# Moving the first block's reciprocal-RMS row broadcast from the end of projection chunk 0 into chunk 1, with the matching ScalarE copy and VectorE evacuation

A Trainium2 kernel in raw Bass, reviewed for correctness before it was run.

## The reference

~~~python
import math
import jax, jax.numpy as jnp
from jax import lax
import numpy as np
D_MODEL = 1024
BATCH = 1
SEQ = 2048
DEPTH = 1
PLE_DIM = 256
RWKV_HEADS = 8
RWKV_HEAD_DIM = 64
RWKV_WIDTH = RWKV_HEADS * RWKV_HEAD_DIM
DECAY_LORA = 64
AAA_LORA = 64
MV_LORA = 32
GATE_LORA = 128
LNX_EPS = 64e-5
SWA_Q_HEADS = 8
SWA_KV_HEADS = 2
SWA_HEAD_DIM = 64
SWA_GROUP = SWA_Q_HEADS // SWA_KV_HEADS
SWA_WIDTH = SWA_Q_HEADS * SWA_HEAD_DIM
SWA_KV_WIDTH = SWA_KV_HEADS * SWA_HEAD_DIM
WINDOW = 128
BLOCK = 128
ATTN_SCALE = 1.0 / math.sqrt(SWA_HEAD_DIM)
REL_BUCKETS = 32
REL_MAX_DIST = 128
MIX_WIDTH = RWKV_WIDTH + SWA_WIDTH
D_FF = 4 * D_MODEL
NORM_EPS = 1e-6
RWKV_COLS = 3 * RWKV_WIDTH + DECAY_LORA + AAA_LORA + GATE_LORA
SWA_COLS = SWA_WIDTH + 2 * SWA_KV_WIDTH
IN_COLS = RWKV_COLS + SWA_COLS
kernel_name = "hymba_rwkv7_swa_sink_hybrid"
def rms_norm(x, g):
    xf = x.astype(jnp.float32)
    y = xf * lax.rsqrt(jnp.mean(xf * xf, axis=-1, keepdims=True) + NORM_EPS)
    return (y * g.astype(jnp.float32)).astype(x.dtype)
def token_shift(z, mu):
    prev = jnp.concatenate([jnp.zeros_like(z[:, :1]), z[:, :-1]], axis=1)
    return z + (prev - z) * mu
def t5_causal_bucket(dist):
    max_exact = REL_BUCKETS // 2
    n = jnp.maximum(dist, 0)
    nf = jnp.maximum(n, 1).astype(jnp.float32)
    large = max_exact + (jnp.log(nf / max_exact) / math.log(REL_MAX_DIST / max_exact)
                         * (REL_BUCKETS - max_exact)).astype(jnp.int32)
    large = jnp.minimum(large, REL_BUCKETS - 1)
    return jnp.where(n < max_exact, n, large)
def rwkv7_scan(r, decay, k, v, kk, a):
    def step(state, inp):
        r_t, w_t, k_t, v_t, kk_t, a_t = inp
        sa = jnp.einsum('bhvk,bhk->bhv', state, -kk_t)
        state = (state * w_t[:, :, None, :]
                 + sa[..., None] * (kk_t * a_t)[:, :, None, :]
                 + v_t[..., None] * k_t[:, :, None, :])
        y = jnp.einsum('bhvk,bhk->bhv', state, r_t)
        return state, y
    B, S, H, N = r.shape
    xs = tuple(jnp.swapaxes(t, 0, 1) for t in (r, decay, k, v, kk, a))
    s0 = jnp.zeros((B, H, N, N), jnp.float32)
    _, y = lax.scan(step, s0, xs)
    return jnp.swapaxes(y, 0, 1)
def swa_sink_attention(q, k, v, sinks, rel_bias):
    B, S = q.shape[0], q.shape[1]
    nb = S // BLOCK
    f32 = jnp.float32
    qb = q.astype(f32).reshape(B, nb, BLOCK, SWA_KV_HEADS, SWA_GROUP, SWA_HEAD_DIM)
    kb = k.astype(f32).reshape(B, nb, BLOCK, SWA_KV_HEADS, SWA_HEAD_DIM)
    vb = v.astype(f32).reshape(B, nb, BLOCK, SWA_KV_HEADS, SWA_HEAD_DIM)
    def with_prev(t):
        prev = jnp.concatenate([jnp.zeros_like(t[:, :1]), t[:, :-1]], axis=1)
        return jnp.concatenate([prev, t], axis=2)
    kw, vw = with_prev(kb), with_prev(vb)
    qi = jnp.arange(BLOCK)[:, None] + BLOCK
    ki = jnp.arange(2 * BLOCK)[None, :]
    dist = qi - ki
    blk = jnp.arange(nb)[:, None, None]
    valid = (dist >= 0) & (dist < WINDOW) & (blk * BLOCK + ki[None] - BLOCK >= 0)
    bias = rel_bias.astype(f32)[t5_causal_bucket(dist)]
    bias = jnp.transpose(bias, (2, 0, 1)).reshape(SWA_KV_HEADS, SWA_GROUP, BLOCK, 2 * BLOCK)
    logits = jnp.einsum('bnqhgd,bnkhd->bnhgqk', qb, kw) * ATTN_SCALE + bias
    logits = jnp.where(valid[None, :, None, None], logits, -jnp.inf)
    sink = sinks.astype(f32).reshape(SWA_KV_HEADS, SWA_GROUP)[None, None, :, :, None, None]
    m = jnp.maximum(jnp.max(logits, axis=-1, keepdims=True), sink)
    e = jnp.exp(logits - m)
    probs = e / (jnp.sum(e, axis=-1, keepdims=True) + jnp.exp(sink - m))
    out = jnp.einsum('bnhgqk,bnkhd->bnqhgd', probs, vw)
    return out.reshape(B, S, SWA_WIDTH).astype(q.dtype)
def setup_inputs(seed: int = 0) -> dict:
    key = jax.random.key(seed)
    ks = iter(jax.random.split(key, 40))
    f32 = jnp.float32
    def nrm(shape, scale):
        return jax.random.normal(next(ks), shape, f32) * scale
    def gain(shape):
        return 1.0 + nrm(shape, 0.05)
    L, Lm1 = DEPTH, DEPTH - 1
    return {
        "x": nrm((BATCH, SEQ, D_MODEL), 1.0),
        "p": nrm((DEPTH, BATCH, SEQ, PLE_DIM), 1.0),
        "norm_mix_g": gain((L, D_MODEL)),
        "w_in": nrm((L, D_MODEL, IN_COLS), D_MODEL ** -0.5),
        "mu_shift": jax.random.uniform(next(ks), (L, RWKV_COLS), f32),
        "w0": jax.random.uniform(next(ks), (L, RWKV_WIDTH), f32, -5.0, 0.0),
        "w_up": nrm((L, DECAY_LORA, RWKV_WIDTH), 0.1),
        "a0": nrm((L, RWKV_WIDTH), 0.1),
        "a_up": nrm((L, AAA_LORA, RWKV_WIDTH), 0.5 * AAA_LORA ** -0.5),
        "g_up": nrm((L, GATE_LORA, RWKV_WIDTH), GATE_LORA ** -0.5),
        "vres_down": nrm((Lm1, D_MODEL, MV_LORA), D_MODEL ** -0.5),
        "mu_vres": jax.random.uniform(next(ks), (Lm1, MV_LORA), f32),
        "v0": 1.0 + nrm((Lm1, RWKV_WIDTH), 0.1),
        "vres_up": nrm((Lm1, MV_LORA, RWKV_WIDTH), 0.5 * MV_LORA ** -0.5),
        "k_k": 0.85 + nrm((L, RWKV_WIDTH), 0.05),
        "k_a": 1.0 + nrm((L, RWKV_WIDTH), 0.05),
        "r_k": nrm((L, RWKV_HEADS, RWKV_HEAD_DIM), 0.1),
        "lnx_g": gain((L, RWKV_WIDTH)),
        "lnx_b": nrm((L, RWKV_WIDTH), 0.01),
        "sinks": nrm((L, SWA_Q_HEADS), 1.0),
        "rel_bias": nrm((REL_BUCKETS, SWA_Q_HEADS), 0.5),
        "w_out": nrm((L, MIX_WIDTH, D_MODEL), MIX_WIDTH ** -0.5),
        "norm_mlp_g": gain((L, D_MODEL)),
        "w_ff_up": nrm((L, D_MODEL, D_FF), D_MODEL ** -0.5),
        "w_ff_down": nrm((L, D_FF, D_MODEL), D_FF ** -0.5),
        "ple_proj": nrm((L, PLE_DIM, D_MODEL), PLE_DIM ** -0.5),
        "ple_norm_g": gain((L, D_MODEL)),
        "ple_gate": nrm((L, D_MODEL, D_MODEL), D_MODEL ** -0.5),
        "final_norm_g": gain((D_MODEL,)),
    }
def reference(x, p, norm_mix_g, w_in, mu_shift, w0, w_up, a0, a_up, g_up,
              vres_down, mu_vres, v0, vres_up, k_k, k_a, r_k, lnx_g, lnx_b,
              sinks, rel_bias, w_out, norm_mlp_g, w_ff_up, w_ff_down,
              ple_proj, ple_norm_g, ple_gate, final_norm_g):
    f32 = jnp.float32
    B, S = x.shape[0], x.shape[1]
    H, N = RWKV_HEADS, RWKV_HEAD_DIM
    v_first = None
    for i in range(DEPTH):
        h = rms_norm(x, norm_mix_g[i])
        w_cols = w_in[i]
        if i > 0:
            w_cols = jnp.concatenate([w_cols, vres_down[i - 1]], axis=1)
        z = h @ w_cols
        zs = token_shift(z[..., :RWKV_COLS].astype(f32), mu_shift[i].astype(f32))
        o = np.cumsum([RWKV_WIDTH, RWKV_WIDTH, RWKV_WIDTH, DECAY_LORA, AAA_LORA])
        r, k, v = zs[..., :o[0]], zs[..., o[0]:o[1]], zs[..., o[1]:o[2]]
        xw, xa, xg = zs[..., o[2]:o[3]], zs[..., o[3]:o[4]], zs[..., o[4]:]
        w = -jax.nn.softplus(-(w0[i].astype(f32) + jnp.tanh(xw) @ w_up[i].astype(f32))) - 0.5
        decay = jnp.exp(-jnp.exp(w))
        if i == 0:
            v_first = v
        else:
            zv = token_shift(z[..., IN_COLS:].astype(f32), mu_vres[i - 1].astype(f32))
            v = v + (v_first - v) * jax.nn.sigmoid(v0[i - 1].astype(f32) + zv @ vres_up[i - 1].astype(f32))
        a = jax.nn.sigmoid(a0[i].astype(f32) + xa @ a_up[i].astype(f32))
        g = jax.nn.sigmoid(xg) @ g_up[i].astype(f32)
        kk = (k * k_k[i].astype(f32)).reshape(B, S, H, N)
        kk = kk / jnp.maximum(jnp.linalg.norm(kk, axis=-1, keepdims=True), 1e-12)
        k = k * (1.0 + (a - 1.0) * k_a[i].astype(f32))
        rh, kh, vh = r.reshape(B, S, H, N), k.reshape(B, S, H, N), v.reshape(B, S, H, N)
        y = rwkv7_scan(rh, decay.reshape(B, S, H, N), kh, vh, kk, a.reshape(B, S, H, N))
        ym = jnp.mean(y, axis=-1, keepdims=True)
        yv = jnp.mean(jnp.square(y - ym), axis=-1, keepdims=True)
        y = ((y - ym) * lax.rsqrt(yv + LNX_EPS)).reshape(B, S, RWKV_WIDTH)
        y = (y * lnx_g[i].astype(f32) + lnx_b[i].astype(f32)).reshape(B, S, H, N)
        y = y + jnp.sum(rh * kh * r_k[i].astype(f32), axis=-1, keepdims=True) * vh
        rwkv_out = (y.reshape(B, S, RWKV_WIDTH) * g).astype(x.dtype)
        zq = z[..., RWKV_COLS:RWKV_COLS + SWA_WIDTH].reshape(B, S, SWA_Q_HEADS, SWA_HEAD_DIM)
        zk = z[..., RWKV_COLS + SWA_WIDTH:RWKV_COLS + SWA_WIDTH + SWA_KV_WIDTH].reshape(B, S, SWA_KV_HEADS, SWA_HEAD_DIM)
        zvv = z[..., RWKV_COLS + SWA_WIDTH + SWA_KV_WIDTH:IN_COLS].reshape(B, S, SWA_KV_HEADS, SWA_HEAD_DIM)
        swa_out = swa_sink_attention(zq, zk, zvv, sinks[i], rel_bias)
        x = x + jnp.concatenate([rwkv_out, swa_out], axis=-1) @ w_out[i]
        u = rms_norm(x, norm_mlp_g[i])
        x = x + jnp.square(jax.nn.relu(u @ w_ff_up[i])) @ w_ff_down[i]
        e = rms_norm(p[i] @ ple_proj[i], ple_norm_g[i])
        x = x + e * jax.nn.sigmoid(x @ ple_gate[i])
    return rms_norm(x, final_norm_g)
_drawn_inputs = setup_inputs
def setup_inputs(seed=0):
    import zlib
    import numpy as np
    out = dict(_drawn_inputs(seed))
    spreads = {}
    factors = {'w_up': 3.183,
     'a0': 3.799,
     'k_k': 14.715,
     'k_a': 2.73,
     'lnx_g': 3.455,
     'lnx_b': 30.276,
     'sinks': 8.0,
     'ple_norm_g': 3.36,
     'rel_bias': 3.228}
    for name, (base, spread) in spreads.items():
        noise = np.random.default_rng([zlib.crc32(name.encode()), seed]).standard_normal(out[name].shape)
        drawn = base * np.exp(spread * noise) if base else spread * noise
        out[name] = __import__('jax').numpy.asarray(drawn.astype(out[name].dtype))
    for name, factor in factors.items():
        out[name] = (out[name] * factor).astype(out[name].dtype)
    return out
~~~

## The kernel before

This version passed the check below.

Parts that the change does not touch are left out, as marked.

~~~python
from contextlib import ExitStack
import numpy as np
import concourse.bass as bass
from concourse import mybir
F32 = mybir.dt.float32
F32R = mybir.dt.float32r
ALU = mybir.AluOpType
ACT = mybir.ActivationFunctionType
AX = mybir.AxisListType
P = 128
SEQ, D, PLE, FF = 2048, 1024, 256, 4096
DK = D // P
TILES = SEQ // P
HEADS, HD = 8, 64
RW = HEADS * HD
PAIRS = RW // P
RWT = 14
ZT = 20
CH = 64
BUCKETS = 32
PADC = P
DECAY = float(np.exp(-0.5))
NEG = -1e30
NORM_EPS, LNX_EPS = 1e-6, 64e-5
EXT = 3 * P
HG, HGD = 4, FF // 4
TBK = 512
BLOCKS = SEQ // TBK
TPB = TBK // P
SUB = 32
LEVELS = 5
SEEN = P // SUB + 1
KEYS = SEEN * SUB
PV = {}
# ... lines 35 to 39 left out
NPV = _at
CC = {}
# ... lines 42 to 46 left out
NCC = _at
def shape_constants():
# ... lines 49 to 62 left out
    put("chunk_start", np.tile(np.arange(P) % CH != 0, (P, 1)))
# ... lines 64 to 104 left out
NORM_PE = upto("turn", 4)
NORM_DVE = [f"{s}{j}" for j in range(TPB) for s in ("inv", "xn")] + upto("lo", DK)
NORM_ACT = [f"{s}{j}" for j in range(TPB) for s in ("ss", "rms")] + upto("hi", DK)
FIRST_ACT = [f"{s}{j}" for j in range(2) for s in ("ss", "rms")] + upto("hi", DK) + [f"{s}{j}" for j in range(2, TPB) for s in ("ss", "rms")] + ["inv_row"]
FIRST_DVE = upto("lo", DK) + ["inv"] + upto("z", ZT)
PROJ_PE = upto("z", ZT)
PROJ_ACT = upto("copy", ZT)
PROJ_DVE = [f"{s}{f}" for f in range(RWT) for s in ("first", "diff", "zs", "keep")]
MIX_PE = (["lora", "gate", "norm", "beta", "alpha", "kappa"] + upto("score", 4) + ["bonus", "av", "att0", "mz0", "mz1", "att1",
           "mz2", "mz3", "mz4", "q", "b", "pv", "uw",
           "sa0", "grow0", "sa1", "grow1", "y", "out"])
MIX_ACT = ["tanh", "sig_g", "kk_sq", "sw", "av", "p_inc", "p_inv", "p_exc", "gate", "beta_t", "avt",
# ... lines 117 to 120 left out
MIX_DVE = (["kk_raw", "cum", "ascale", "kk_max", "kk_inv", "cumx", "kmod", "kka", "v_t", "alpha", "beta", "rk", "kappa", "ends", "rho", "alpha_t", "kappa_t"]
# ... lines 122 to 124 left out
MIX_STEPS = 26
# ... lines 126 to 130 left out
FIN_PE = (each("out", 2, 4) + upto("turn", DK)
# ... lines 132 to 137 left out
FIN_ACT = (upto("ss0_", 4) + upto("ss1_", 3) + upto("hi", 4) + ["ss1_3"] + [f"hi{k}" for k in range(4, DK)] + ["rms"]
# ... lines 139 to 141 left out
FIN_DVE = (each("out_add", 2, 4) + upto("lo", 4) + ["ss"] + [f"lo{k}" for k in range(4, DK)] + ["inv", "inv_sq"]
# ... lines 143 to 147 left out
END_ACT = upto("sum0_", 4) + ["sum1_0", "rms0"] + [f"{s}{j - (s == 'left')}" for j in range(1, 4) for s in ("sum1_", "rms", "left")] + ["left3"]
END_DVE = upto("gained", 4) + ["rest"] + [f"{s}{j}" for j in range(4) for s in ("inv", "right")]
LAST_ACT = upto("fss", 4) + upto("frms", 4)
LAST_DVE = [f"{s}{j}" for j in range(4) for s in ("finv", "fout")]
FIN_CHUNKS = 8 + HG * 16 + 2 + 8
PRODUCTS = ("P1", "P5", "P6", "P3", "P7", "P2", "P4")
INTO = {"P1": (0, 0), "P5": (1, 1), "P6": (0, 1), "P3": (0, 1), "P7": (1, 1), "P2": (0, 0), "P4": (1, 0)}
PIECES = 2 * len(PRODUCTS)
UP_ORDER = (0, 4, 1, 5, 2, 6, 3, 7)
adds_of = lambda g, p: [f"add{p}_{g}_{j}" for j in range(2)]
LAST_FIN_CHUNKS = 8 + HG * (8 + PIECES) + 2 + 8
LEAD, SLOTS = 2, 3
# ... lines 160 to 182 left out
FIN_PE_LAST = last_block(FIN_PE, "up0_0", "ple0_0", ff_pe)
FIN_ACT_LAST = last_block(FIN_ACT, "relu0_0", "e_copy0_0", ff_act)
FIN_DVE_LAST = last_block(FIN_DVE, "h_lo0_0", "x2_lo0", ff_dve)
BESIDE_PROJ = (4, 6, 6, 9, 9, 11, 13, 14, 15, 17, 19, 21, 22, 24, 25, 26, 27, 28, 30, 31, 32, 34, 35, 35, 37, 39, 39, 40, 40, 41, 42,
# ... lines 187 to 189 left out
BESIDE_FIN = (0, 2, 2, 3, 3, 6, 6, 8, 11, 13, 19, 23, 25, 27, 29, 30, 32, 33, 34, 35, 36, 37, 39, 39, 41, 41, 42, 42, 42, 46, 46,
# ... lines 191 to 217 left out
STAGES = {}
# ... lines 219 to 222 left out
def finish_layer(nc, x, p, mixT, out, params, consts, ple_g, final_g, w_out, w_up, w_down, w_ple, w_gate, first_block):
# ... lines 224 to 226 left out
    with ExitStack() as ctx:
        sb = lambda n, s, d=F32: ctx.enter_context(nc.sbuf_tensor(n, s, d))
        sem = lambda n: ctx.enter_context(nc.semaphore(n))
        ps = ctx.enter_context(nc.psum_tensor("ps", [P, 8, 512], F32))
# ... lines 231 to 341 left out
        CONSTS = 7
# ... lines 343 to 347 left out
        LAST_CHUNK = fin_chunk(BLOCKS - 1, LAST_FIN_CHUNKS - 1)
        FIRST_AHEAD = fin_chunk(BLOCKS - 1, 8)
        AFTER_AHEAD = fin_chunk(BLOCKS - 1, 8 + HG * (8 + PIECES))
# ... lines 351 to 403 left out
        with nc.Block() as block:
            @block.sync
            def _(sp):
# ... lines 407 to 461 left out
                def proj(b):
                    for f in range(ZT):
# ... lines 464 to 467 left out
                        sp.wait_ge(*(proj_dve.done(b, f"zs{f}") if f < RWT else z_copied(b, f)))
                        sp.dma_start(zT[f, :, PADC + b * TBK:PADC + (b + 1) * TBK], tmp[:, f % 2, :]).then_inc(z_stored[f % 2], 16)
                        if b == BLOCKS - 1 and f == 15:
                            load_h(0)
# ... lines 472 to 474 left out
                    if b == 0:
                        sp.wait_ge(set_up, 7)
                        load_qkv(0)
                        load_rw(0)
# ... lines 479 to 498 left out
                def fin(b):
# ... lines 500 to 504 left out
                    for i in range(8):
                        chunk()
                        yield
                        if i == 0:
                            if b:
                                sp.wait_ge(*fin_dve.done(b - 1, "x_add1_3"))
                            else:
                                sp.wait_ge(*normed(BLOCKS - 1, "xn3"))
                            sp.dma_start(xr[:, :, :], x[b * TBK:(b + 1) * TBK, :].rearrange("(j p) d -> p j d", p=P)).then_inc(x_in, 16)
                        if i == 5:
                            if b:
# ... lines 516 to 553 left out
                def load_gain(of):
                    sp.dma_start(gain, of.broadcast_to([P, D])).then_inc(gain_in, 16)
                def store_out(b):
                    for j in range(TPB):
                        if b < BLOCKS - 1:
                            sp.wait_ge(*last_dve.done(b, f"fout{j}"))
                        else:
                            sp.wait_ge(*end_act.done(0, f"left{j}"))
                            sp.wait_ge(*end_dve.done(0, f"right{j}"))
                        sp.dma_start(out[b * TBK + j * P:b * TBK + (j + 1) * P, :], e[:, j, :]).then_inc(out_stored, 16)
                whole_program(norm, proj, mix, fin)
                store_out(BLOCKS - 1)
                sp.wait_ge(out_stored, 16 * TPB * BLOCKS)
            @block.tensor
            def _(pe):
                T = nc.tensor
                used = 0
                def begin(n):
                    nonlocal used
                    assert used == n
                    used += 1
                    pe.wait_ge(w_lo_done, n + 1)
                    return slot_of(n)
                def norm_round(b, r):
                    if r == 0:
                        for j in range(TPB):
                            pe.wait_ge(*normed(b, f"xn{j}"))
                    else:
                        pe.wait_ge(*normed(b, f"lo{2 * r - 1}"))
                    for k in (2 * r, 2 * r + 1):
                        for j in range(TPB):
                            mm = T.transpose(ps[:, norm_bank(b, k), j * P:(j + 1) * P], e[:, j, k * P:(k + 1) * P], ident)
                    mm.then_inc(norm_pe.mark(f"turn{r}"), 1)
                def norm(b):
                    pe.wait_ge(ident_in, 16)
                    for j in range(TPB):
                        for _ in range(4 if j else 0):
                            T.matmul(ps[:, DK - 1, (TPB - 1) * P:], ident, ident, start=True, stop=True)
                        pe.wait_ge(x_tile_in[j], 16)
                        for k in range(DK):
                            mm = T.transpose(ps[:, norm_bank(b, k), j * P:(j + 1) * P], xr[:, j, k * P:(k + 1) * P], ident)
                            if j == TPB - 1 and k % 2:
                                mm.then_inc(norm_pe.mark(f"turn{k // 2}"), 1)
                    yield
                def proj(b):
                    hi, lo = hT[b % 2]
                    for f in range(ZT):
                        s = begin(proj_chunk(b, f))
                        if f == 0 and b:
                            pe.wait_ge(*normed(b, f"lo{DK - 1}"))
                        if b or f >= 2:
                            pe.wait_ge(*(z_copied(b, f - 2) if f >= 2 else z_copied(b - 1, ZT - 2 + f)))
                        if b == 0 and f == 1:
                            pe.wait_ge(ext_in, 32)
                            pe.wait_ge(relb_one, 1)
                            T.matmul(ps[0:HEADS, M0, 0:EXT], relb, oneh, start=True, stop=True).then_inc(ext_ps, 1)
                        dst = ps[:, f % 2, :]
                        for k in range(DK):
                            wh, wl = (w[:, s, k * P:(k + 1) * P] for w in (w_hi, w_lo))
                            if f == 0 and b == 0:
                                pe.wait_ge(*normed(b, f"lo{k}"))
                            mm = T.matmul(dst, wh, hi[:, k, :], start=(k == 0), stop=False)
                            if k == 0:
                                mm.then_inc(w_used, 1)
                            T.matmul(dst, wh, lo[:, k, :], start=False, stop=False)
                            mm = T.matmul(dst, wl, hi[:, k, :], start=False, stop=(k == DK - 1))
                            if k == 3:
                                yield
                        mm.then_inc(proj_pe.mark(f"z{f}"), 1)
                        if f == 0 and b == 0:
                            pe.wait_ge(*normed(0, "inv"))
                            for j in range(TPB):
                                o = T.transpose(ps[:, 2, j * P:(j + 1) * P], stat[:, 0, j:j + 1].broadcast_to([P, P]), ident)
                            o.then_inc(first_row, 1)
                        yield
                        if b < BLOCKS - 1 and f in (10, 12, 14, 16):
                            norm_round(b + 1, f // 2 - 5)
                            yield
                def mix(t):
                    after = lambda marks, step: pe.wait_ge(*marks.done(t, step))
                    pair = lambda h: (h % 2, h // 2)
                    quad = lambda f, a: a * PAIRS + f
                    def scores(r):
                        for j in (2 * r, 2 * r + 1):
                            for i in range(P // SUB):
                                for kv in range(2):
                                    rows = half64(kv)
                                    mm = T.matmul(ps[sub32(i), M1 + kv, (j % 2) * KEYS:(j % 2 + 1) * KEYS], qT[rows, j, sub32(i)],
                                                  kT[rows, i * SUB:i * SUB + KEYS], start=True, stop=True)
                        mm.then_inc(mix_pe.mark(f"att{r}"), 1)
                    def probs_by_values():
                        for m in range(SEEN):
                            for i in range(P // SUB):
                                for kv in range(2):
                                    mm = T.matmul(ps[half64(kv), M0 + i, 0:P], v_win[sub32(i), m, half64(kv)],
                                                  pt[sub32(i), kv, :, m * SUB:(m + 1) * SUB], start=(m == 0), stop=(m == SEEN - 1))
                        mm.then_inc(mix_pe.mark("pv"), 1)
                    def tokens_major(name, bank, src):
# ... lines 652 to 654 left out
                    if t:
                        pe.wait_ge(*mix_dve.done(t - 1, "rw"))
                    else:
                        pe.wait_ge(ext_sb, 1)
                    yield
                    after(mix_act, "sig_g")
# ... lines 661 to 712 left out
                    mm.then_inc(mix_pe.mark("av"), 1)
                    pe.wait_ge(qkv_in, 16 * (2 + P // SUB) * (t + 1))
                    scores(0)
                    yield
# ... lines 717 to 767 left out
                    after(mix_dve, "wT")
                    pe.wait_ge(set_up, 7)
                    if t:
                        pe.wait_ge(*mix_dve.done(t - 1, "state1"))
                    for h in range(HEADS):
                        a, f = pair(h)
# ... lines 774 to 1002 left out
            def _(act):
                S = nc.scalar
# ... lines 1005 to 1019 left out
                def norm_sums(b, j):
# ... lines 1021 to 1024 left out
                    if b == 1:
                        act.wait_ge(first_row, 1)
                    S.activation(e[:, j, :], xr[:, j, :], ACT.Square, accum_out=stat[:, 0, j:j + 1]).then_inc(marks.mark(f"ss{j}"), 1)
                    act.wait_ge(*marks.done(n, f"ss{j}"))
                    S.activation(stat[:, 0, j:j + 1], stat[:, 0, j:j + 1], ACT.Sqrt, scale=1.0 / D, bias=eps[:, 0:1]).then_inc(
                        marks.mark(f"rms{j}"), 1)
                def norm_high(b, r):
# ... lines 1032 to 1039 left out
                def norm(b):
                    act.wait_ge(set_up, 2)
                    for j in range(2):
                        norm_sums(b, j)
# ... lines 1044 to 1054 left out
                    if f == 3:
                        act.wait_ge(row_st, 16)
                        act.dma_start(bass.AP(skew, EXT, [[P * EXT, HEADS], [EXT, SUB - 1], [1, EXT]]),
                                      bass.AP(skew, 0, [[P * EXT, HEADS], [0, SUB - 1], [1, EXT]])).then_inc(skew_st, 16)
                    if f == 12:
                        act.wait_ge(skew_st, 16)
                        for i in range(P // SUB):
                            act.dma_start(bias[sub32(i), :, :], bass.AP(skew, P - 1, [[EXT - 1, SUB], [P * EXT, HEADS], [1, KEYS]])).then_inc(bias_in, 16)
                def copy_z(b, f):
                    act.wait_ge(*proj_pe.done(b, f"z{f}"))
                    if f < RWT:
                        act.wait_ge(*(proj_dve.done(b, f"keep{f - 2}") if f >= 2 else proj_dve.done(b - 1, f"keep{RWT - 2 + f}")))
                        dst = zraw[:, f % 2, 1:TBK + 1]
                    else:
                        act.wait_ge(z_stored[f % 2], 16 * (b * (ZT // 2) + f // 2))
                        dst = tmp[:, f % 2, :]
                    S.activation(dst, ps[:, f % 2, :], ACT.Copy).then_inc(proj_act.mark(f"copy{f}"), 1)
                def proj(b):
                    for f in range(ZT):
                        high(proj_chunk(b, f) + 1)
                        yield
                        if b == 0 and f == 0:
                            for j in range(2, TPB):
                                norm_sums(0, j)
                            act.wait_ge(first_row, 1)
                            S.activation(row0, ps[:, 2, :], ACT.Copy).then_inc(first_act.mark("inv_row"), 1)
                        if b < BLOCKS - 1 and 3 <= f < 3 + TPB:
                            norm_sums(b + 1, f - 3)
                        if b:
                            copy_z(b, f)
                        if b == BLOCKS - 1 and f >= 18:
                            split_mix(0, 2 * (f - 18))
                            split_mix(0, 2 * (f - 18) + 1)
                        if b == 0:
                            bias_rows(f)
                            if f >= 4 and f - 4 < CONSTS:
                                dst, src = mix_consts[f - 4]
                                act.dma_start(dst, src, allow_slow_non_contiguous=True).then_inc(mix_in_c, 16)
                        yield
                        if b < BLOCKS - 1 and f in (10, 12, 14, 16):
                            norm_high(b + 1, f // 2 - 5)
                            yield
                def mix(t):
                    after = lambda marks, step: act.wait_ge(*marks.done(t, step))
                    if t == 0:
                        act.wait_ge(mix_in_c, 16 * CONSTS)
                        act.wait_ge(set_up, 7)
                    def exps(r):
                        after(mix_dve, f"gap{r}")
# ... lines 1104 to 1106 left out
                        S.activation(esink[:, :], gap[:, :], ACT.Exp).then_inc(mix_act.mark(f"esink{r}"), 1)
                    def copy(step, dst, src, made):
                        after(mix_pe, made)
                        S.activation(dst, src, ACT.Copy).then_inc(mix_act.mark(step), 1)
                    for step in range(MIX_STEPS):
                        if step == 0:
                            act.wait_ge(rw_in, 16 * (t + 1))
                            S.activation(zs[0:HD, 12, :], zs[0:HD, 12, :], ACT.Tanh).then_inc(mix_act.mark("tanh"), 1)
                            S.activation(zs[:, 13, :], zs[:, 13, :], ACT.Sigmoid).then_inc(mix_act.mark("sig_g"), 1)
                            after(mix_dve, "kk_raw")
                            S.activation(work[:, T1, :], work[:, KK, :], ACT.Square).then_inc(mix_act.mark("kk_sq"), 1)
# ... lines 1118 to 1152 left out
                def fin(b):
# ... lines 1154 to 1160 left out
                    def sums(n, j):
                        done(fin_dve, f"out_add{n}_{j}")
                        if n or j:
                            done(fin_act, f"ss{(4 * n + j - 1) // 4}_{(j - 1) % 4}")
                        S.activation(tmp[:, 0, :], xr[:, j, n * 512:(n + 1) * 512], ACT.Square, accum_out=stat[:, 4 + n, j:j + 1]).then_inc(
                            fin_act.mark(f"ss{n}_{j}"), 1)
                    for i in range(8):
# ... lines 1168 to 1171 left out
                        if i in (4, 5):
                            if b == 0:
                                for s in range(2):
                                    act.wait_ge(z_stored[s], 16 * (ZT // 2) * BLOCKS)
                            for j in (2 * i - 8, 2 * i - 7):
                                sums(0, j)
# ... lines 1178 to 1190 left out
                    done(fin_dve, "ss")
                    S.activation(stat[:, 5, :], stat[:, 4, :], ACT.Sqrt, scale=1.0 / D, bias=eps[:, 0:1]).then_inc(fin_act.mark("rms"), 1)
                    def ff_last(g, s):
                        i = UP_ORDER[s]
# ... lines 1195 to 1261 left out
                    for i in range(8):
# ... lines 1263 to 1265 left out
                        if i == 0:
                            for j in range(4):
                                done(fin_act, f"ess{j - 1}" if j else "e_copy1_3")
                                S.activation(junk, e[:, j, :], ACT.Square, accum_out=stat[:, 2, j:j + 1]).then_inc(fin_act.mark(f"ess{j}"), 1)
                            for j in range(4):
                                done(fin_act, f"ess{j}")
                                S.activation(stat[:, 2, j:j + 1], stat[:, 2, j:j + 1], ACT.Sqrt, scale=1.0 / D, bias=eps[:, 0:1]).then_inc(
                                    fin_act.mark(f"erms{j}"), 1)
                        if b < BLOCKS - 1 and i in (4, 5):
# ... lines 1275 to 1279 left out
                        if i % 4 == 3:
                            n = i // 4
                            for j in range(4):
                                done(fin_pe, f"gate{n}_{j}")
                                if n or j >= 2:
                                    done(fin_dve, f"gmul{n if j >= 2 else n - 1}_{(j + 2) % 4}")
                                S.activation(tmp[:, j % 2, :], ps[:, j, :], ACT.Sigmoid).then_inc(fin_act.mark(f"sig{n}_{j}"), 1)
                        yield
                junk = tmp[:, :, :].rearrange("p a t -> p (a t)")
                def end_sum(j, n):
                    act.wait_ge(*fin_dve.done(BLOCKS - 1, f"x_add{n}_{j}"))
                    S.activation(end_junk[:, 4 * n + j, :], e[:, j, n * 512:(n + 1) * 512], ACT.Square,
                                 accum_out=stat[:, 3 + n, j:j + 1]).then_inc(end_act.mark(f"sum{n}_{j}"), 1)
                def end_left(j):
                    act.wait_ge(*end_dve.done(0, f"inv{j}"))
                    act.wait_ge(*end_dve.done(0, f"gained{j}"))
                    S.activation(e[:, j, 0:512], xr[:, j, 0:512], ACT.Copy, scale=stat[:, 3, j:j + 1]).then_inc(end_act.mark(f"left{j}"), 1)
                def last_sum(b, j, to):
                    act.wait_ge(*fin_dve.done(b, f"x_add1_{j}"))
                    S.activation(to, e[:, j, :], ACT.Square, accum_out=stat[:, 3, j:j + 1]).then_inc(last_act.mark(f"fss{j}"), 1)
                def last_rms(b, j):
                    act.wait_ge(*last_act.done(b, f"fss{j}"))
                    S.activation(stat[:, 3, j:j + 1], stat[:, 3, j:j + 1], ACT.Sqrt, scale=1.0 / D, bias=eps[:, 0:1]).then_inc(
                        last_act.mark(f"frms{j}"), 1)
                def last_sums(b, part):
# ... lines 1305 to 1318 left out
                mix_consts = ((ones[:, :], hrows), (sink[:, :], sinks.broadcast_to([P, HEADS])),
                              (lora[0:HD, :], w_lora), (lora[HD:P, :], a_lora), (gup[:, :], g_lora),
                              (ln[:, 0, :], lnx_g.rearrange("o (f p) -> p (o f)", p=P)), (ln[:, 1, :], lnx_b.rearrange("o (f p) -> p (o f)", p=P)))
                act.wait_ge(set_up, 1)
                S.activation(stat[:, 3, 0:1], eps[:, :], ACT.Sqrt)
                whole_program(norm, proj, mix, fin)
                for j in range(TPB):
                    end_sum(j, 1)
                    act.wait_ge(*end_act.done(0, f"sum1_{j}"))
                    act.wait_ge(*end_dve.done(0, "rest"))
                    S.activation(stat[:, 3, j:j + 1], stat[:, 4, j:j + 1], ACT.Sqrt, scale=1.0 / D, bias=stat[:, 5, j:j + 1]).then_inc(
                        end_act.mark(f"rms{j}"), 1)
                    if j:
# ... lines 1332 to 1334 left out
            def _(pool):
                for b in range(BLOCKS):
                    if b:
                        pool.wait_ge(*last_dve.done(b - 1, f"fout{TPB - 1}"))
                    else:
                        pool.wait_ge(*proj_dve.done(BLOCKS - 1, f"keep{RWT - 1}"))
                    blocks = p[b * TBK:(b + 1) * TBK, :].rearrange("(t i) (k a d) -> a i k t d", i=SUB, a=P // SUB, d=SUB)
                    for a in range(P // SUB):
# ... lines 1343 to 1350 left out
                def add_quarter(p, g, src):
                    pool.wait_ge(quarter_in[p], 16 * (g + 1))
                    pool.dma_start(quarters[:, of_sums[p], :, :], src, accum_op=ALU.add).then_inc(quarter_sum[p], 16)
                pool.wait_ge(h_in, 16 * BLOCKS)
                for g in range(HG):
# ... lines 1356 to 1370 left out
            def _(dve):
                V = nc.vector
                def low(n):
# ... lines 1374 to 1376 left out
                    s = slot_of(n)
                    V.tensor_tensor(of_low(s), raw_of(n), of_high(s).bitcast(F32), ALU.subtract).then_inc(w_lo_done, 1)
                def norm_scale(b, j):
                    dve.wait_ge(*norm_act.done(b - 1, f"rms{j}"))
                    V.reciprocal(stat[:, 0, j:j + 1], stat[:, 0, j:j + 1]).then_inc(norm_dve.mark(f"inv{j}"), 1)
                    dve.wait_ge(*normed(b, f"inv{j}"))
                    V.tensor_scalar(e[:, j, :], xr[:, j, :], stat[:, 0, j:j + 1], None, ALU.mult).then_inc(norm_dve.mark(f"xn{j}"), 1)
                def norm_low(b, r):
                    for k in (2 * r, 2 * r + 1):
                        dve.wait_ge(*(norm_act.done(b - 1, f"hi{k}") if b else first_act.done(0, f"hi{k}")))
                        V.scalar_tensor_tensor(hT[b % 2][1][:, k, :], ps[:, norm_bank(b, k), :], gain_of[0][:, k:k + 1],
                                               hT[b % 2][0][:, k, :].bitcast(F32), ALU.mult, ALU.subtract).then_inc(
                            (norm_dve if b else first_dve).mark(f"lo{k}"), 1)
                def split_mix(b, c):
                    dve.wait_ge(*h_act.done(b, f"hi{c}"))
                    part = slice(2 * c, 2 * c + 2)
                    V.tensor_tensor(h_lo[:, part, :], h_lo[:, part, :].bitcast(F32), h_hi[:, part, :].bitcast(F32),
                                    ALU.subtract).then_inc(h_dve.mark(f"lo{c}"), 1)
                def norm(b):
                    low(0)
                    dve.wait_ge(par_in, 16)
                    for r in range(4):
                        norm_low(b, r)
                    V.tensor_scalar(omka[:, :], col("k_a"), -1.0, 1.0, ALU.mult, ALU.add).then_inc(set_up, 1)
                    yield
                def proj(b):
                    for f in range(ZT):
                        low(proj_chunk(b, f) + 1)
                        yield
                        if b == 0 and f == 0:
                            dve.wait_ge(*first_act.done(0, f"rms{TPB - 1}"))
                            V.reciprocal(stat[:, 0, :], stat[:, 0, :]).then_inc(first_dve.mark("inv"), 1)
                            dve.wait_ge(*first_act.done(0, "inv_row"))
                        if b < BLOCKS - 1 and 3 <= f < 3 + TPB:
                            norm_scale(b + 1, f - 3)
                        if b == 0:
                            dve.wait_ge(*proj_pe.done(0, f"z{f}"))
                            if f < RWT:
                                if f >= 2:
                                    dve.wait_ge(*proj_dve.done(0, f"keep{f - 2}"))
                                dst = zraw[:, f % 2, 1:TBK + 1]
                            else:
                                dve.wait_ge(z_stored[f % 2], 16 * (f // 2))
                                dst = tmp[:, f % 2, :]
                            V.tensor_tensor(dst, ps[:, f % 2, :], row0, ALU.mult).then_inc(first_dve.mark(f"z{f}"), 1)
                        if f < RWT:
                            now, before = zraw[:, f % 2, 1:TBK + 1], zraw[:, f % 2, 0:TBK]
                            if b == 0 and f == 0:
                                dve.wait_ge(set_up, 3)
                            if f >= 2:
                                dve.wait_ge(*proj_dve.done(b, f"keep{f - 2}"))
                            elif b:
                                dve.wait_ge(*proj_dve.done(b - 1, f"keep{RWT - 2 + f}"))
                            V.tensor_copy(zraw[:, f % 2, 0:1], edge[:, f:f + 1]).then_inc(proj_dve.mark(f"first{f}"), 1)
                            dve.wait_ge(*z_copied(b, f))
                            dve.wait_ge(*proj_dve.done(b, f"first{f}"))
                            if b or f >= 2:
                                dve.wait_ge(z_stored[f % 2], 16 * (b * (ZT // 2) + f // 2))
                            V.tensor_tensor(tmp[:, f % 2, :], before, now, ALU.subtract).then_inc(proj_dve.mark(f"diff{f}"), 1)
                            dve.wait_ge(*proj_dve.done(b, f"diff{f}"))
                            V.scalar_tensor_tensor(tmp[:, f % 2, :], tmp[:, f % 2, :], col("mu")[:, f:f + 1], now, ALU.mult, ALU.add).then_inc(
                                proj_dve.mark(f"zs{f}"), 1)
                            V.tensor_copy(edge[:, f:f + 1], zraw[:, f % 2, TBK:TBK + 1]).then_inc(proj_dve.mark(f"keep{f}"), 1)
                        if b == BLOCKS - 1 and f >= 18:
                            split_mix(0, 2 * (f - 18))
                            split_mix(0, 2 * (f - 18) + 1)
                        yield
                        if b < BLOCKS - 1 and f in (10, 12, 14, 16):
                            norm_low(b + 1, f // 2 - 5)
                            yield
                def mix(t):
                    after = lambda marks, step: dve.wait_ge(*marks.done(t, step))
                    own = lambda step: dve.wait_ge(*mix_dve.done(t, step))
                    r, v = zs[:, 0:4, :], zs[:, 8:12, :]
                    if t == 0:
                        dve.wait_ge(mix_in_c, 16 * CONSTS)
                        dve.wait_ge(con_in, 16)
                        dve.wait_ge(bias_in, 16 * (P // SUB))
                        dve.wait_ge(set_up, 7)
                    def logits(n):
                        after(mix_pe, f"att{n}")
                        for kv in range(2):
                            hs = slice(4 * kv + 2 * n, 4 * kv + 2 * n + 2)
                            o = V.scalar_tensor_tensor(logit[:, 2 * kv:2 * kv + 2, :].rearrange("p h t -> p (h t)"), ps[:, M1 + kv, 0:2 * KEYS], HD ** -0.5,
                                                       bias[:, hs, :].rearrange("p h t -> p (h t)"), ALU.mult, ALU.add)
                        if t == 0:
                            o.then_inc(set_up, 1)
                            dve.wait_ge(set_up, 8 + n)
                            for i in range(P // SUB):
                                before = logit[sub32(i), :, 0:P - i * SUB]
# ... lines 1467 to 1475 left out
                        V.tensor_scalar(neg[:, :], top[:, :], -1.0, None, ALU.mult).then_inc(mix_dve.mark(f"neg{n}"), 1)
                        V.tensor_tensor(two(gap), of_round, two(top), ALU.subtract).then_inc(mix_dve.mark(f"gap{n}"), 1)
                    def probabilities(n):
                        after(mix_act, f"esink{n}")
                        V.tensor_tensor(den[:, :], den[:, :], esink[:, :], ALU.add).then_inc(mix_dve.mark(f"den{n}"), 1)
                        own(f"den{n}")
                        V.reciprocal(den[:, :], den[:, :]).then_inc(mix_dve.mark(f"inv{n}"), 1)
                        own(f"inv{n}")
                        V.tensor_tensor(logit, logit, over(den[:, :], KEYS), ALU.mult).then_inc(mix_dve.mark(f"probs{n}"), 1)
# ... lines 1485 to 1493 left out
                    def chunk_of_state(c):
                        after(mix_pe, f"grow{c}")
                        V.tensor_tensor(grow, ps[:, M0 + c, 0:PAIRS * HD].rearrange("p (f v) -> p f v", f=PAIRS), state[:, c, :, :],
                                        ALU.add).then_inc(mix_dve.mark(f"grow{c}"), 1)
                        own(f"grow{c}")
                        V.tensor_tensor(state[:, 1 - c, :, :], grow, ends[:, :, c:c + 1].broadcast_to([P, PAIRS, HD]), ALU.mult).then_inc(
                            mix_dve.mark(f"state{c}"), 1)
                    y3 = y.rearrange("p (h v) -> p h v", h=HEADS)
                    y_ps = ps[:, M2:M2 + 2, PAIRS * HD:].rearrange("p a (f v) -> p f a v", f=PAIRS)
                    k = zs[:, 4:8, :]
                    for step in range(MIX_STEPS):
                        if step == 0:
                            dve.wait_ge(rw_in, 16 * (t + 1))
                            V.tensor_tensor(four(KK), k, over(col("k_k"), P), ALU.mult).then_inc(mix_dve.mark("kk_raw"), 1)
                        if step == 2:
                            after(mix_act, "sw")
# ... lines 1510 to 1520 left out
                        if step == 3:
                            own("cum")
                            V.tensor_tensor(four(SW), four(CUM), four(SW), ALU.subtract).then_inc(mix_dve.mark("cumx"), 1)
                            own("ascale")
                            V.tensor_tensor(four(KM), k, four(KM), ALU.mult).then_inc(mix_dve.mark("kmod"), 1)
# ... lines 1526 to 1553 left out
                        if step == 7:
                            for n in range(4):
                                after(mix_pe, f"score{n}")
                                h0 = 4 * (n // 2) + n % 2
                                V.tensor_tensor(bm[:, h0:h0 + 3:2, :, :].rearrange("p h a t -> p h (a t)"),
                                                ps[:, M0 + n, :].rearrange("p (h x) -> p h x", h=2),
                                                cst("score_mask").unsqueeze(1).broadcast_to([P, 2, 4 * CH]), ALU.mult).then_inc(mix_dve.mark(f"mask{n}"), 1)
                        if step == 8:
                            own("mask3")
# ... lines 1563 to 1569 left out
                        if 8 <= step < 8 + LEVELS:
                            l = step - 8
                            if l:
                                after(mix_pe, f"mz{l - 1}")
                                V.tensor_tensor(xx[:, 1, :, :], ps[:, M0, ((l - 1) % 2) * 256:((l - 1) % 2) * 256 + 256].rearrange("p (q t) -> p q t", q=HEADS), xx[:, 1, :, :],
                                                ALU.add).then_inc(mix_dve.mark(f"z{l}"), 1)
                            own(f"z{l}" if l else "init")
                            V.tensor_tensor(xx[:, 0, :, :], xx[:, 1, :, :],
# ... lines 1578 to 1909 left out
def build(nc, t, out):
    zT = nc.dram_tensor("zT", [ZT, P, PADC + SEQ], F32, kind="Internal")
    mixT = nc.dram_tensor("mixT", [2 * PAIRS, P, SEQ], F32, kind="Internal")
    skew = nc.dram_tensor("skew", [HEADS * P * EXT + P], F32, kind="Internal")
    norm_and_project(nc, t["x"], t["w_in"], t["params"], t["consts"], zT, t["onehot"], t["rel_bias"], skew)
    with ExitStack() as ctx:
        first_block = (ctx.enter_context(nc.sbuf_tensor("wraw_f", [P, 2, 4, 512], F32)),
                       ctx.enter_context(nc.sbuf_tensor("stage_f", [P, 4, D], F32)),
                       [ctx.enter_context(nc.semaphore(f"raw_in{s}_f")) for s in range(2)],
                       ctx.enter_context(nc.semaphore("first_mix_in_f")))
# ... lines 1920 to 1923 left out
def kernel(**inputs):
# ... lines 1925 to 1928 left out
    t = {k[3:]: nc.dram_tensor(k, v.shape, mybir.dt.from_np(v.dtype), kind="ExternalInput").ap() for k, v in arrays.items()}
    out = nc.dram_tensor("out_y", (SEQ, D), F32, kind="ExternalOutput").ap()
# ... lines 1931 to 1934 left out
~~~

## The change

In block 0 the projection runs on unnormalised activations, and the result is scaled on the way out of PSUM by a row of reciprocal RMS values. TensorE builds that row by transposing a broadcast of `stat`, which made it wait for all the norm sums directly after chunk 0. The change places the transposes after the fourth k step of chunk 1, so TensorE can start chunk 1 while ScalarE and VectorE finish the statistics. ScalarE copies the row at `f == 1`, and VectorE evacuates chunk 0 and then chunk 1 there through a shared `take_z` helper.

~~~diff
--- before.py
+++ after.py
@@ -616,16 +616,16 @@
                             if k == 0:
                                 mm.then_inc(w_used, 1)
                             T.matmul(dst, wh, lo[:, k, :], start=False, stop=False)
                             mm = T.matmul(dst, wl, hi[:, k, :], start=False, stop=(k == DK - 1))
+                            if f == 1 and b == 0 and k == 3:
+                                pe.wait_ge(*normed(0, "inv"))
+                                for j in range(TPB):
+                                    o = T.transpose(ps[:, 2, j * P:(j + 1) * P], stat[:, 0, j:j + 1].broadcast_to([P, P]), ident)
+                                o.then_inc(first_row, 1)
                             if k == 3:
                                 yield
                         mm.then_inc(proj_pe.mark(f"z{f}"), 1)
-                        if f == 0 and b == 0:
-                            pe.wait_ge(*normed(0, "inv"))
-                            for j in range(TPB):
-                                o = T.transpose(ps[:, 2, j * P:(j + 1) * P], stat[:, 0, j:j + 1].broadcast_to([P, P]), ident)
-                            o.then_inc(first_row, 1)
                         yield
                         if b < BLOCKS - 1 and f in (10, 12, 14, 16):
                             norm_round(b + 1, f // 2 - 5)
                             yield
@@ -1075,8 +1075,9 @@
                         yield
                         if b == 0 and f == 0:
                             for j in range(2, TPB):
                                 norm_sums(0, j)
+                        if b == 0 and f == 1:
                             act.wait_ge(first_row, 1)
                             S.activation(row0, ps[:, 2, :], ACT.Copy).then_inc(first_act.mark("inv_row"), 1)
                         if b < BLOCKS - 1 and 3 <= f < 3 + TPB:
                             norm_sums(b + 1, f - 3)
@@ -1398,46 +1399,52 @@
                     for r in range(4):
                         norm_low(b, r)
                     V.tensor_scalar(omka[:, :], col("k_a"), -1.0, 1.0, ALU.mult, ALU.add).then_inc(set_up, 1)
                     yield
+                def take_z(b, f):
+                    if b == 0:
+                        dve.wait_ge(*proj_pe.done(0, f"z{f}"))
+                        if f < RWT:
+                            if f >= 2:
+                                dve.wait_ge(*proj_dve.done(0, f"keep{f - 2}"))
+                            dst = zraw[:, f % 2, 1:TBK + 1]
+                        else:
+                            dve.wait_ge(z_stored[f % 2], 16 * (f // 2))
+                            dst = tmp[:, f % 2, :]
+                        V.tensor_tensor(dst, ps[:, f % 2, :], row0, ALU.mult).then_inc(first_dve.mark(f"z{f}"), 1)
+                    if f < RWT:
+                        now, before = zraw[:, f % 2, 1:TBK + 1], zraw[:, f % 2, 0:TBK]
+                        if b == 0 and f == 0:
+                            dve.wait_ge(set_up, 3)
+                        if f >= 2:
+                            dve.wait_ge(*proj_dve.done(b, f"keep{f - 2}"))
+                        elif b:
+                            dve.wait_ge(*proj_dve.done(b - 1, f"keep{RWT - 2 + f}"))
+                        V.tensor_copy(zraw[:, f % 2, 0:1], edge[:, f:f + 1]).then_inc(proj_dve.mark(f"first{f}"), 1)
+                        dve.wait_ge(*z_copied(b, f))
+                        dve.wait_ge(*proj_dve.done(b, f"first{f}"))
+                        if b or f >= 2:
+                            dve.wait_ge(z_stored[f % 2], 16 * (b * (ZT // 2) + f // 2))
+                        V.tensor_tensor(tmp[:, f % 2, :], before, now, ALU.subtract).then_inc(proj_dve.mark(f"diff{f}"), 1)
+                        dve.wait_ge(*proj_dve.done(b, f"diff{f}"))
+                        V.scalar_tensor_tensor(tmp[:, f % 2, :], tmp[:, f % 2, :], col("mu")[:, f:f + 1], now, ALU.mult, ALU.add).then_inc(
+                            proj_dve.mark(f"zs{f}"), 1)
+                        V.tensor_copy(edge[:, f:f + 1], zraw[:, f % 2, TBK:TBK + 1]).then_inc(proj_dve.mark(f"keep{f}"), 1)
                 def proj(b):
                     for f in range(ZT):
                         low(proj_chunk(b, f) + 1)
                         yield
                         if b == 0 and f == 0:
                             dve.wait_ge(*first_act.done(0, f"rms{TPB - 1}"))
                             V.reciprocal(stat[:, 0, :], stat[:, 0, :]).then_inc(first_dve.mark("inv"), 1)
+                        if b == 0 and f == 1:
                             dve.wait_ge(*first_act.done(0, "inv_row"))
                         if b < BLOCKS - 1 and 3 <= f < 3 + TPB:
                             norm_scale(b + 1, f - 3)
-                        if b == 0:
-                            dve.wait_ge(*proj_pe.done(0, f"z{f}"))
-                            if f < RWT:
-                                if f >= 2:
-                                    dve.wait_ge(*proj_dve.done(0, f"keep{f - 2}"))
-                                dst = zraw[:, f % 2, 1:TBK + 1]
-                            else:
-                                dve.wait_ge(z_stored[f % 2], 16 * (f // 2))
-                                dst = tmp[:, f % 2, :]
-                            V.tensor_tensor(dst, ps[:, f % 2, :], row0, ALU.mult).then_inc(first_dve.mark(f"z{f}"), 1)
-                        if f < RWT:
-                            now, before = zraw[:, f % 2, 1:TBK + 1], zraw[:, f % 2, 0:TBK]
-                            if b == 0 and f == 0:
-                                dve.wait_ge(set_up, 3)
-                            if f >= 2:
-                                dve.wait_ge(*proj_dve.done(b, f"keep{f - 2}"))
-                            elif b:
-                                dve.wait_ge(*proj_dve.done(b - 1, f"keep{RWT - 2 + f}"))
-                            V.tensor_copy(zraw[:, f % 2, 0:1], edge[:, f:f + 1]).then_inc(proj_dve.mark(f"first{f}"), 1)
-                            dve.wait_ge(*z_copied(b, f))
-                            dve.wait_ge(*proj_dve.done(b, f"first{f}"))
-                            if b or f >= 2:
-                                dve.wait_ge(z_stored[f % 2], 16 * (b * (ZT // 2) + f // 2))
-                            V.tensor_tensor(tmp[:, f % 2, :], before, now, ALU.subtract).then_inc(proj_dve.mark(f"diff{f}"), 1)
-                            dve.wait_ge(*proj_dve.done(b, f"diff{f}"))
-                            V.scalar_tensor_tensor(tmp[:, f % 2, :], tmp[:, f % 2, :], col("mu")[:, f:f + 1], now, ALU.mult, ALU.add).then_inc(
-                                proj_dve.mark(f"zs{f}"), 1)
-                            V.tensor_copy(edge[:, f:f + 1], zraw[:, f % 2, TBK:TBK + 1]).then_inc(proj_dve.mark(f"keep{f}"), 1)
+                        if b == 0 and f == 1:
+                            take_z(0, 0)
+                        if b or f:
+                            take_z(b, f)
                         if b == BLOCKS - 1 and f >= 18:
                             split_mix(0, 2 * (f - 18))
                             split_mix(0, 2 * (f - 18) + 1)
                         yield
~~~

## The check

The check is the build for the chip, then a run in the instruction-level simulator with its race detector on. The run must end, and the outputs must be finite and agree with the reference within bounds. The ways it can end:

A. it passes
B. a data race: two accesses to the same memory (SBUF, PSUM or DRAM) that nothing orders, a PSUM bank conflict among them
C. a semaphore race: a wait that different increments can meet, or an increment or clear that is not ordered with a wait and can change what the wait sees
D. deadlock or hang: instructions wait on each other for ever, whether the build finds the cycle, the simulator stops, or the run times out
E. NaN or inf turns up in an output or on the way
F. wrong values: finite, but they differ from the reference by more than the check allows
G. a read of memory that was never written or still holds another tile's data, or an access out of bounds
H. the build refuses the kernel: no space, an operand or instruction that the hardware rules do not allow, or a check of the builder such as low-precision accumulation
I. the chip stops the program with an error

## The review, before the run

**Cross-engine cycle, the largest risk.** TensorE now waits inside chunk 1, so each thing that its wait needs must not come from later work.
- TensorE at `f == 1, k == 3` waits for `normed(0, "inv")`. VectorE issues that at `f == 0`, after `low(1)` and `rms3`. ScalarE makes `rms3` at `f == 0` through `norm_sums(0, j)`, and no longer waits for `first_row` there.
- ScalarE at `f == 1` runs `high(2)` and then waits for `first_row`. If `high(2)` needs `w_used`, chunk 1's increment comes at `k == 0`, before the new wait.
- VectorE at `f == 1` runs `low(2)`, waits for `inv_row`, then evacuates z0 and z1.
- TensorE at `f == 2` needs `w_lo_done >= 3`, which `low(2)` gives, and `z_copied(0, 0)`. Both come from VectorE's `f == 1`. There is no cycle.

**SP, the place of least trust.** SP waits for `zs0` at its `f == 0`, and `zs0` now comes after `low(2)`. Raw chunk 2 must therefore be issued before that wait. Likely loads run ahead of their use, so chunk 2 is issued before that wait. A lead of one would hang here: `high(2)` would wait for a load queued behind `zs0`. A chunk loaded after `zs0` is only later. Likewise the loads behind `ext_in` must not be issued by SP after `zs0`, since TensorE waits for `ext_in` before the transposes. Both sit in omitted lines, but set-up placement is the natural reading.

**PSUM bank 2.** Its block-0 norm contents were read by `hi2` and `lo2`, and chunk 0 waits for every `lo{k}`. ScalarE reads the row after `first_row`. The next writer is `norm_round(1, …)` from `f == 10`, which waits for `xn3`. VectorE issues that at `f == 6`, after its `inv_row` wait. The bias matmul at `f == 1` writes bank `M0`. Mix uses `M0 + n` for four n beside fin, whose gate products use banks 0 to 3, so `M0` is 4 and does not meet bank 2.

**Open accumulation group.** The transposes fall between `start` and `stop` of bank 1's group. The Trainium skill's PSUM page limits the clearing of written bits to the output's own bank and quadrants, so bank 1 keeps its partial sum. Mix work is already interleaved at the same `k == 3` yield. The transposes use `o`, so `mm` still carries `z1`.

**`stat[:, 0, :]`.** VectorE's reciprocal is ordered before the transposes by `inv`. Block 1's `norm_sums` overwrites `stat` at `f >= 3` only after `first_row`.

**`row0`.** ScalarE writes it once. Both `take_z(0, 0)` and `take_z(0, 1)` follow the `inv_row` wait. Later chunks are on the same queue.

**Bank reuse.** TensorE chunk 2 waits for z0 before bank 0, and chunk 3 waits for z1 before bank 1. Delaying z0 by a chunk cannot lose data.

**Mark order and counts.** `first_dve` still runs lo0–7, inv, z0, z1. `proj_dve` still runs first0, diff0, zs0, keep0, first1. `inv_row` remains the last `first_act` mark. `first_row` is raised once and waited for at 1.

**Trips.** In block 0, `f == 0` skips `take_z`, `f == 1` calls it for 0 and then 1, and later f call it once. For `b >= 1`, `if b or f` calls it on every f, f = 0 included. Every chunk is taken exactly once. Yield counts on the three changed engines are unchanged, so the static interleaving does not shift.

**`zraw`, `tmp`, `edge`.** Chunks 0 and 1 use different halves, and the old waits moved intact. The `set_up >= 3` wait is kept for chunk 0.

**Numerics and operands.** The same instructions act on the same operands; only their positions change.

Chances: A 0.87, B 0.03, C 0.01, D 0.06, E 0.005, F 0.01, G 0.005, H 0.01, I 0.00.

Forecast: A

## The result

The version passed the check. It also gave the right result on a Trainium2 chip.

## Which parts matter

Each of these was run through the same check:

- the change without its part at lines 620 to 620 (from `if k == 3:`) of the kernel before: deadlocked ("DeadlockException: Deadlock detected! / simulate(): machine quiescent with 42 timeline(s) still parked — deadlock: /   core 0 I-1777: parked on DeviceAcquire { device: Engine { engine: PE, component: WAIT_STAGE }, role: OTHER, parts: DeviceParts { mask: 65535, mode: 0 } }")
- the change without its part at lines 1412 to 1439 (from `if b == 0:`) of the kernel before: read memory that it had not written, or went out of bounds ("RuntimeError: Attempt to read data for sbuf tensor work (id: 35) accessed memory that's uninitialized")

## Why

**The row broadcast inside chunk 1.** TensorE reaches the new block at `f == 1`, `k == 3`. It waits there for `normed(0, "inv")`, which VectorE raises in its own trip `f == 0` after `rms3`. ScalarE makes `rms3` in its trip `f == 0`. In the printed lines neither engine needs anything from TensorE's chunk 1 to get that far, and the passing run confirms that the wait is met.

The run without the part at line 620 keeps the deletion of the old transposes and drops the new ones, so nothing executes `o.then_inc(first_row, 1)`. In code order:
- ScalarE at `f == 1` waits at `act.wait_ge(first_row, 1)`, and nothing raises that semaphore.
- VectorE at `f == 1` waits for `inv_row`, which ScalarE would raise just after that wait.
- TensorE at the top of `f == 2` waits for `z_copied(b, f - 2)`, that is z0, which VectorE would evacuate after its `inv_row` wait.

This reading fits the reported deadlock with a PE instruction parked. The message does not tie that instruction to a trip.

That run shows the broadcast is needed. It does not test its position. The latest safe place follows from the code: if the transposes stood in chunk 2 after the z0 wait, TensorE would wait first for z0 and only later raise `first_row`, on which z0 depends. That would be a cycle (not run).

**VectorE's delayed chunk 0.** The `inv_row` wait moved from `f == 0` to `f == 1`, so the first use of `row0` had to move with it. `take_z(0, 0)` under `if b == 0 and f == 1:`, with `if b or f:` guarding the ordinary call, does that. The run without the part at lines 1412 to 1439 kept the old inline body, which multiplies by `row0` at `f == 0` with no wait for `inv_row` before it. It stopped with a read of uninitialised bytes in tensor `work`. The natural reading is that `row0` is a view of `work`. Its definition is left out, and the message names no instruction.

**Each chunk once.** In block 0, trip 0 takes nothing, trip 1 takes chunks 0 and 1 in that order, and later trips take their own. For later blocks `b or f` is true on every trip. The mark order z0, z1 and first0 to keep0 before first1 is kept.

**Banks.** Chunk 1 accumulates in bank `f % 2` = 1 while the transposes write bank 2, so they cannot clear the open group's written bits. Had the row been put in bank 1, chunk 1's partial sum would have been overwritten (not run). Chunk 2 reuses bank 0 only after z0, so a late z0 stalls TensorE and loses nothing.

**Not settled.** The passing run shows that `low(2)` does not depend on a load queued behind SP's wait for `zs0`, but the load code is left out, so the margin is unseen. Whether the move saves time is not shown. Nor was it run whether the moved ScalarE and VectorE waits could have stayed in trip 0. By the visible order, leaving them there looks like a stall and not a cycle.

## On a chip

Little is left open for correctness, since this version also gave the right result on a Trainium2 chip. One hardware rule the move leans on, that a starting write clears bits only in its own PSUM bank and quadrants, is stated as measured on the Trainium skill's PSUM page. Nothing shown gives the timing.

## The review in hindsight

The forecast was right. The deciding step was tracing TensorE's new wait back through `inv` and `rms3`, and then forward through `first_row`, `inv_row` and z0 to TensorE's own wait at `f == 2`, finding "There is no cycle." The run without the transposes breaks that same chain at `first_row`.

The line "Both `take_z(0, 0)` and `take_z(0, 1)` follow the `inv_row` wait" named the order that the second run shows to be necessary. The review did not say what an evacuation left in trip 0 would do, namely read an unwritten row.

The place it trusted least, SP's loads behind the `zs0` wait, lay in omitted lines. It put 0.06 on a hang in all, and the pass closed the doubt for this version. For `stat`, its statement that block 1's `norm_sums` comes only after `first_row` is borne out by the explicit `act.wait_ge(first_row, 1)` under `if b == 1:` in `norm_sums`.

## What to carry to other kernels

When a producer is moved later in one engine's stream and the consumer's wait is moved after it, move the consumer's first use with that wait; a use left ahead of the wait can read bytes that nobody has written. Then check that the producer still stands before every wait on its own engine that depends on its result. For a starting write slipped into an open accumulation group, check that it targets another PSUM bank or quadrant, because such a write clears the written bits per bank and quadrant, and that every earlier and later user of that bank and quadrant is ordered with it. When work for one trip is folded into the next, count that every index is still taken once and in order.
